# A change to a kernel

A Trainium2 kernel in raw Bass. Each change is traced through the code before it is run; then its result is given, and at the end why.

## The inputs

From the reference program:

~~~python
D_MODEL = 1024
BATCH = 1
SEQ = 256
DEPTH = 4
N_MIXERS = 3
FOX_HEADS = 16
FOX_HEAD_DIM = D_MODEL // FOX_HEADS
Q_BLOCK = 128
S5_GROUP = 16
S5_GROUPS = D_MODEL // S5_GROUP
S5_STATE = 64
SCAN_CHUNK = 128
POOL_WINDOWS = (2, 4, 8, 16)
POOL_GROUP = D_MODEL // len(POOL_WINDOWS)
D_FF = ((8 * D_MODEL + 3 * 256 - 1) // (3 * 256)) * 256
DN_ALPHA = (2.0 * DEPTH) ** 0.25
DN_BETA = (8.0 * DEPTH) ** -0.25
LN_EPS = 1e-5
N_FOX = (DEPTH + 2) // 3
N_S5 = (DEPTH + 1) // 3
N_POOL = DEPTH // 3
kernel_name = "fox_s5_pool_interleaved_deepnorm"
_drawn_inputs = setup_inputs
def setup_inputs(seed: int = 0) -> dict:
    key = jax.random.key(seed)
    ks = jax.random.split(key, 32)
    f32 = jnp.float32
    def nrm(k, shape, sc):
        return jax.random.normal(k, shape, f32) * sc
    d = D_MODEL
    a_im_base = math.pi * jnp.arange(S5_STATE, dtype=f32)
    return {
        "x": nrm(ks[0], (BATCH, SEQ, d), 1.0),
        "ln_g": 1.0 + nrm(ks[1], (DEPTH, 2, d), 0.02),
        "ln_b": nrm(ks[2], (DEPTH, 2, d), 0.02),
        "fox_w_qkv": nrm(ks[3], (N_FOX, d, 3 * d), d ** -0.5),
        "fox_w_f": nrm(ks[4], (N_FOX, d, FOX_HEADS), 0.1 * d ** -0.5),
        "fox_b_f": jax.random.uniform(ks[5], (N_FOX, FOX_HEADS), f32, 1.0, 6.0),
        "fox_w_o": nrm(ks[6], (N_FOX, d, d), DN_BETA * d ** -0.5),
        "s5_w_in": nrm(ks[7], (N_S5, d, d), d ** -0.5),
        "s5_a_re": -0.5 + nrm(ks[8], (N_S5, S5_GROUPS, S5_STATE), 0.01),
        "s5_a_im": a_im_base + nrm(ks[9], (N_S5, S5_GROUPS, S5_STATE), 0.01),
        "s5_log_dt": jax.random.uniform(ks[10], (N_S5, S5_GROUPS), f32, math.log(1e-3), math.log(1e-1)),
        "s5_b_re": nrm(ks[11], (N_S5, S5_GROUPS, S5_STATE, S5_GROUP), (2 * S5_GROUP) ** -0.5),
        "s5_b_im": nrm(ks[12], (N_S5, S5_GROUPS, S5_STATE, S5_GROUP), (2 * S5_GROUP) ** -0.5),
        "s5_c_re": nrm(ks[13], (N_S5, S5_GROUPS, S5_GROUP, S5_STATE), S5_STATE ** -0.5),
        "s5_c_im": nrm(ks[14], (N_S5, S5_GROUPS, S5_GROUP, S5_STATE), S5_STATE ** -0.5),
        "s5_d": nrm(ks[15], (N_S5, d), 1.0),
        "s5_w_glu": nrm(ks[16], (N_S5, d, 2 * d), DN_BETA * d ** -0.5),
        "s5_b_glu": nrm(ks[17], (N_S5, 2 * d), 0.02),
        "pool_w_in": nrm(ks[18], (N_POOL, d, d), d ** -0.5),
        "pool_w_grp": nrm(ks[19], (N_POOL, len(POOL_WINDOWS), POOL_GROUP, POOL_GROUP), POOL_GROUP ** -0.5),
        "pool_scale": 1.0 + nrm(ks[20], (N_POOL, d), 0.02),
        "pool_w_out": nrm(ks[21], (N_POOL, d, d), DN_BETA * d ** -0.5),
        "ffn_w1": nrm(ks[22], (DEPTH, d, D_FF), d ** -0.5),
        "ffn_w3": nrm(ks[23], (DEPTH, d, D_FF), d ** -0.5),
        "ffn_w2": nrm(ks[24], (DEPTH, D_FF, d), DN_BETA * D_FF ** -0.5),
    }
def setup_inputs(seed=0):
    import zlib
    import numpy as np
    out = dict(_drawn_inputs(seed))
    spreads = {}
    factors = {'fox_w_f': 37.087,
     's5_a_re': 64.0,
     's5_a_im': 64.0,
     's5_log_dt': 64.0,
     's5_b_re': 64.0,
     's5_b_im': 64.0,
     's5_c_re': 64.0,
     's5_c_im': 64.0,
     's5_b_glu': 28.294,
     'pool_scale': 76.324}
    for name, (base, spread) in spreads.items():
        noise = np.random.default_rng([zlib.crc32(name.encode()), seed]).standard_normal(out[name].shape)
        drawn = base * np.exp(spread * noise) if base else spread * noise
        out[name] = __import__('jax').numpy.asarray(drawn.astype(out[name].dtype))
    for name, factor in factors.items():
        out[name] = (out[name] * factor).astype(out[name].dtype)
    return out
~~~

## The kernel

This version passes the check below. Parts that the changes do not touch are left out, as marked.

~~~python
from contextlib import ExitStack
import numpy as np
import concourse.bass as bass
from concourse import mybir
F32 = mybir.dt.float32
F32R = mybir.dt.float32r
I32 = mybir.dt.int32
ALU = mybir.AluOpType
ACT = mybir.ActivationFunctionType
AX_X = mybir.AxisListType.X
P = 128
SEQ = 256
D = 1024
KC = D // P
TM = SEQ // P
HALF = 512
# ... lines 17 to 21 left out
GROUPS, GC, ST = 64, 16, 64
STEP = P // GC
NBLK = SEQ // STEP
# ... lines 25 to 37 left out
MIXERS = ("fox", "s5", "pool", "fox")
MIX_TILES = {"fox": T_FOX, "s5": T_S5, "pool": T_POOL}
C_ID = 0
C_PERM = C_ID + P
# ... lines 42 to 69 left out
def build(nc, t, layers=DEPTH, last_ffn=True):
    starts = []
    at = 0
    for l in range(layers):
        starts.append(at)
        at += MIX_TILES[MIXERS[l]] + T_FFN
    n_tiles = at
# ... lines 77 to 83 left out
        place, before, held = [], [], {}
# ... lines 85 to 104 left out
    place, before = ring()
    with ExitStack() as ctx:
        def sb(name, shape, dt=F32):
            return ctx.enter_context(nc.sbuf_tensor(name, shape, dt))
        def sem(name):
            return ctx.enter_context(nc.semaphore(name))
        def overlay(*specs):
            with ExitStack() as inner:
                return [inner.enter_context(nc.sbuf_tensor(n, s, d)) for n, s, d in specs]
        bank = [ctx.enter_context(nc.psum_tensor(f"bank{i}", [P, HALF], F32)) for i in range(8)]
        cst = sb("cst", [P, C_N])
        raw = sb("raw", [P, RAW, D])
        whi = sb("whi", [P, SPL, D], F32R)
        wlo = sb("wlo", [P, SPL, D], F32R)
        x_tm = sb("x_tm", [P, TM, D])
        with ExitStack() as inner:
            xboth = inner.enter_context(nc.sbuf_tensor("xboth", [P, KC, 2, SEQ], F32R))
        xhi, xlo = xboth[:, :, 0, :], xboth[:, :, 1, :]
        toepA = sb("toepA", [P, GROUPS // 2, P])
        silu = sb("silu", [P, SEQ])
        hval = sb("hval", [P, SEQ])
        with ExitStack() as inner:
            hhi = inner.enter_context(nc.sbuf_tensor("hhi", [P, 2, SEQ], F32R))
            hlo = inner.enter_context(nc.sbuf_tensor("hlo", [P, 2, SEQ], F32R))
        zg, = overlay(("zg", [HEADS, 4, SEQ], F32))
        turn_sb = sb("turn_sb", [P, 2, HALF])
        stats = sb("stats", [P, 2, 6])
# ... lines 132 to 134 left out
        with ExitStack() as inner:
            inner.enter_context(nc.sbuf_tensor("below_h3", [P, D + HALF], F32))
# ... lines 137 to 139 left out
        _, qa_late = overlay(("below_qa_late", [P, 3 * 2 * D], F32), ("qa_late", [KQ, HEADS, SEQ], F32))
        _, far_hi, far_lo = overlay(("below_far", [P, 4 * 2 * D], F32), ("far_hi", [P, D], F32R), ("far_lo", [P, D], F32R))
        slot = [sb(f"slot{i}", [P, 2 * D]) for i in range(5)]
# ... lines 143 to 153 left out
        ohi, olo = overlay(("ohi", [P, KC, SEQ], F32R), ("olo", [P, KC, SEQ], F32R))
        cosT, sinT = overlay(("cosT", [P, GROUPS, NBLK], F32), ("sinT", [P, GROUPS, NBLK], F32))
        sb("held", [P, 2 * KC * SEQ])
        ka, vt, sc, pT, ones, wf_hi, wf_lo = overlay(
# ... lines 158 to 161 left out
        _, qa_first = overlay(("below_qa_first", [P, EXT * D], F32), ("qa_first", [KQ, HEADS, SEQ], F32))
        ext, = overlay(("ext", [P, EXT, 2, D], F32R))
# ... lines 164 to 169 left out
        up_part = [cosT[:, 8 * i:8 * i + 8, :].rearrange("p g n -> p (g n)") for i in range(2)]
# ... lines 171 to 202 left out
        raw_landed = [sem(f"raw_landed{i}") for i in range(RAW)]
        w_hi, w_lo, w_used = sem("w_hi"), sem("w_lo"), sem("w_used")
        small_landed, cst_landed, prm_landed, id_landed = sem("small_landed"), sem("cst_landed"), sem("prm_landed"), sem("id_landed")
        qa0_rows = sem("qa0_rows")
        wfhi_sb, wflo_sb, gate_c, mag_ready = sem("wfhi_sb"), sem("wflo_sb"), sem("gate_c"), sem("mag_ready")
        later_landed, x_landed, bglu_landed = sem("later_landed"), [sem("x0_landed"), sem("x1_landed")], sem("bglu_landed")
        ones_set, bhi_sb, blo_sb = sem("ones_set"), sem("bhi_sb"), sem("blo_sb")
        up1_lo, up3_lo, up1_sum = sem("up1_lo"), sem("up3_lo"), sem("up1_sum")
        sub_done, zeros_set = sem("sub_done"), sem("zeros_set")
        var_ready, std_ready = sem("var_ready"), sem("std_ready")
        xn_ready = [sem("xn0_ready"), sem("xn1_ready")]
        up_ps, hT_ps = sem("up_ps"), sem("hT_ps")
        xnT_ready, xhi_ready, xT_ready = sem("xnT_ready"), sem("xhi_ready"), sem("xT_ready")
        gb_landed = sem("gb_landed")
        silu_ready = sem("silu_ready")
        h_ready, hhi_ready, hlo_ready = sem("h_ready"), sem("hhi_ready"), sem("hlo_ready")
        dve_own, act_own, pool_own = sem("dve_own"), sem("act_own"), sem("pool_own")
        stored = sem("stored")
        out_ready = [sem("out0_ready"), sem("out1_ready")]
        gate_ps, gate_z, gate_l, ka_rows, qa_rows = sem("gate_ps"), sem("gate_z"), sem("gate_l"), sem("ka_rows"), sem("qa_rows")
        v_sb, q_sb, k_sb = sem("v_sb"), sem("q_sb"), sem("k_sb")
        s_ps, s_sb, e_sb, p_sb = sem("s_ps"), sem("s_sb"), sem("e_sb"), sem("p_sb")
        pT_ps, pT_sb, o_ps, ohi_sb, olo_sb = sem("pT_ps"), sem("pT_sb"), sem("o_ps"), sem("ohi_sb"), sem("olo_sb")
        prm_act, prm_dve = sem("prm_act"), sem("prm_dve")
        lam_ready, zz_ready, bc_scaled, b0_copied, turns = sem("lam_ready"), sem("zz_ready"), sem("bc_scaled"), sem("b0_copied"), sem("turns")
        wb_ps, bt_sb, bt_made, m_ps, m_sb, m_d, m_st, zero_st, tables = (
            sem(n) for n in ("wb_ps", "bt_sb", "bt_made", "m_ps", "m_sb", "m_d", "m_st", "zero_st", "tables"))
        u_ps, ug0_sb, ug1_sb = sem("u_ps"), sem("ug0_sb"), sem("ug1_sb")
        tp_ld = [sem(f"tp_ld{j}") for j in range(4)]
        u0_sb, u1_sb, uT_ps, uT_sb = sem("u0_sb"), sem("u1_sb"), sem("uT_ps"), sem("uT_sb")
        u2_ld = [sem("u2_ld0"), sem("u2_ld1")]
        by_n_ps, by_n_sb = sem("by_n_ps"), sem("by_n_sb")
        st_ps, st_sb, sw_ps, rot_sb, g_sb, gw_ps, hs_sb = (sem(n) for n in ("st_ps", "st_sb", "sw_ps", "rot_sb", "g_sb", "gw_ps", "hs_sb"))
        y_ps, y_sb, yT_ps, yhi_sb, ylo_sb = (sem(n) for n in ("y_ps", "y_sb", "yT_ps", "yhi_sb", "ylo_sb"))
        glu_ps, sig_sb = sem("glu_ps"), sem("sig_sb")
        pads_zero = sem("pads_zero")
        pu_sb, pm_sb, phi_sb, plo_sb = sem("pu_sb"), sem("pm_sb"), sem("phi_sb"), sem("plo_sb")
        pg_ps, zhi_sb, zlo_sb = sem("pg_ps"), sem("zhi_sb"), sem("zlo_sb")
        ident = cst[:, C_ID:C_ID + P]
        sgn = cst[:, C_SGN:C_SGN + 1]
# ... lines 243 to 245 left out
        u_tm = slot[0][:, :].rearrange("p (m d) -> p m d", m=TM)
# ... lines 247 to 251 left out
        Ust, Ssb, Hs = g3(2), g3(3), g3(1)
        rotq, tmpq = turn_sb[:, 0, :], turn_sb[:, 1, :]
        rot3, tmp3 = (v.rearrange("p (g n) -> p g n", g=16) for v in (rotq, tmpq))
        BA, BB = (slot[1][:, i * D:(i + 1) * D].rearrange("p (g c) -> p g c", g=GROUPS) for i in range(2))
        CA, CB = (slot[3][:, i * D:(i + 1) * D].rearrange("p (g c) -> p g c", g=GROUPS) for i in range(2))
# ... lines 257 to 262 stand in the diff
        pool_u = [slot[1][:, i * 544:(i + 1) * 544].rearrange("p (h c) -> p h c", h=2) for i in range(2)]
        pool_s = [slot[1][:, 1088:1632].rearrange("p (h c) -> p h c", h=2), slot[3][:, 1024:1568].rearrange("p (h c) -> p h c", h=2)]
        pool_m = [slot[3][:, i * HALF:(i + 1) * HALF].rearrange("p (h c) -> p h c", h=2) for i in range(2)]
        pool_order = [6, 7, 4, 5, 2, 3, 0, 1]
        FIRST = [(wf[:, :, :, :], t["wf"]), (bf[:, :], t["bf"])]
# ... lines 268 to 275 left out
        def _(sp):
            sp.dma_start(cst[:, 0:P], t["consts"][:, 0:P]).then_inc(id_landed, 16)
            sp.dma_start(x_tm[:, 0, :], t["x"][0:P, :]).then_inc(x_landed[0], 16)
            for c in range(RAW):
                sp.dma_start(raw[:, c, :], t["w"][c]).then_inc(raw_landed[c], 16)
                if c == 1:
                    sp.dma_start(cst[:, P:], t["consts"][:, P:]).then_inc(cst_landed, 16)
                    for dst, src in FIRST:
                        sp.dma_start(dst, src).then_inc(small_landed, 16)
# ... lines 285 to 287 left out
            def u_moves(h):
                sp.wait_ge(u1_sb, h + 1)
                for j in (2 * h, 2 * h + 1):
                    sp.dma_start(U2[32 * j + 16:32 * j + 32, :, :], u_tm[:, 1, 256 * j:256 * j + 256]).then_inc(u2_ld[h], 16)
            def toep_moves(T0):
                sp.wait_ge(m_st, 16 * 64)
# ... lines 294 to 296 left out
                for j in (2, 3):
                    sp.wait_ge(by_n_ps, j)
                    toep_load(j)
                sp.wait_ge(by_n_ps, 4)
                for r in range(4):
                    at = r // 2 * D + r % 2 * HALF
                    sp.dma_start(bglu[32 * r:32 * r + 1, :], t["b_glu"][:, at:at + HALF]).then_inc(bglu_landed, 16)
# ... lines 304 to 309 left out
            def tile_at(c):
                for l in range(layers):
                    at = c - starts[l]
                    if MIXERS[l] == "pool" and at in range(MIX_TILES["pool"]):
                        return starts[l] + (pool_order + [KC + 1, KC + 2 + 6, KC + 2 + 7, KC] + [KC + 2 + k for k in pool_order[2:]])[at]
                    at = c - starts[l] - MIX_TILES[MIXERS[l]]
                    if at in range(T_FFN):
                        return c - at + ffn_order[at]
                return c
            for c in range(RAW, n_tiles):
                sp.wait_ge(w_lo, c - RAW + 1)
                for dst, src in LATER.get(c - KC - RAW, []):
                    sp.dma_start(dst, src).then_inc(later_landed, 16)
                if T1 <= c < T1 + KC:
                    h, k = (c - T1) // 4, T1 + 2 * ((c - T1) % 4)
                    sp.dma_start(raw[:, c % RAW, :].rearrange("p (k d) -> p k d", k=2),
                                 t["w"][k:k + 2, :, h * HALF:(h + 1) * HALF].rearrange("k p d -> p k d")).then_inc(raw_landed[c % RAW], 16)
# ... lines 327 to 334 left out
            sp.dma_start(t["out"][P:SEQ, 0:HALF], x_tm[:, 1, 0:HALF]).then_inc(stored, 16)
        @block.gpsimd
        def _(pool):
            pool.wait_ge(cst_landed, 16)
            own = [0]
            def step(ins):
                own[0] += 1
                ins.then_inc(pool_own, 1)
                pool.wait_ge(pool_own, own[0])
# ... lines 344 to 388 left out
            def s5_turns():
# ... lines 390 to 394 left out
                nc.gpsimd.memset(cosT[:, :, 0:1], 1.0)
                step(nc.gpsimd.memset(sinT[:, :, 0:1], 0.0))
                k = 1
                while k < NBLK:
# ... lines 399 to 401 left out
                    cmul(cosT[:, :, k:2 * k], sinT[:, :, k:2 * k], cosT[:, :, 0:k], sinT[:, :, 0:k], bc(a[0]), bc(a[1]), e1, e2)
# ... lines 403 to 408 left out
            for l in range(layers):
# ... lines 410 to 422 left out
                for k in range(2):
# ... lines 424 to 431 left out
                    if n == 1 and layers > 1:
                        pool.wait_ge(m_d, 1)
                        toep = t["toep"].rearrange("p (g n) -> p g n", g=GROUPS)
                        for s in range(STEP):
                            for j in range(4):
                                for h in range(2):
                                    pool.dma_start(toep[s * GC:(s + 1) * GC, 16 * j + 8 * h:16 * j + 8 * h + 8, s * GC:P],
                                                   Msb[h][32 * j:32 * j + GC, :, 0:P - s * GC]).then_inc(m_st, 16)
                    n += 1
        @block.scalar
        def _(act):
            nxt = [0]
            own = [0]
            def step(ins):
                own[0] += 1
                ins.then_inc(act_own, 1)
                act.wait_ge(act_own, own[0])
# ... lines 449 to 459 left out
            def hi_to(c):
                while nxt[0] <= min(c, n_tiles - 1):
                    hi(nxt[0])
                    nxt[0] += 1
# ... lines 464 to 475 left out
            def ln(n, ahead, table, last_gate=None):
# ... lines 477 to 487 left out
                hi_to(ahead)
# ... lines 489 to 493 left out
            def ffn(l, n):
# ... lines 495 to 498 left out
                def split_to(c):
                    hi_to(min(c, top))
# ... lines 501 to 506 left out
                def wide_silu(c, used1, between):
                    act.wait_ge(w_used, used1)
                    nc.scalar.copy(up_part[0], bank[4][:, SEQ:HALF]).then_inc(up1_lo, 1)
# ... lines 510 to 513 left out
                    nc.scalar.copy(up_part[1], bank[5][:, SEQ:HALF]).then_inc(up3_lo, 1)
# ... lines 515 to 528 left out
                def bt_block(b):
                    for i in range(2):
                        act.wait_ge(wb_ps, 2 * b + i + 1)
                        nc.scalar.copy(BT[:, 8 * b + 4 * i:8 * b + 4 * i + 4, :], bank[6 + i][:, :].rearrange("p (g n) -> p g n", g=4)).then_inc(bt_sb, 1)
                def m_half(h):
                    for i in range(2):
                        act.wait_ge(m_ps, 2 * h + i + 1)
                        nc.scalar.copy(Msb[h][:, 4 * i:4 * i + 4, :], bank[6 + i][:, :].rearrange("p (g n) -> p g n", g=4)).then_inc(m_sb, 1)
# ... lines 537 to 546 left out
                if s5_here:
                    act.wait_ge(bc_scaled, 1)
                    nc.scalar.copy(BTs[:, :, STEP - 1, :], BA).then_inc(b0_copied, 1)
# ... lines 550 to 556 left out
            def fox(l, f):
# ... lines 558 to 561 left out
                for c in range(KC):
                    hi_to(T0 + c + 2 + (AHEAD if l > 0 else 0))
# ... lines 564 to 567 left out
                    if l == 0 and c in (3, 4, 6, 7):
                        i = (3, 4, 6, 7).index(c)
                        ins = nc.scalar.copy(qa_of(0)[HD:KQ, 4 * i:4 * i + 4, :],
# ... lines 571 to 573 left out
                    if c == 5:
                        act.wait_ge(gate_c, f + 1)
                        nc.scalar.copy(ka[HD:KQ, :, :], zg[:, 0, :].unsqueeze(1).to_broadcast([HEADS, HEADS, SEQ])).then_inc(ka_rows, 1)
# ... lines 577 to 579 left out
                for j in range(2):
                    act.wait_ge(w_used, T0 + KC)
                    nc.scalar.copy(vt[:, 0, j * HALF:(j + 1) * HALF], bank[j][:, :]).then_inc(v_sb, 1)
                E1 = PAIRS * f
                E2 = HEADS * f
                for j in range(PAIRS + 2):
                    tq = T0 + KC + 2 * j
                    more = ahead_at(l, j)
                    if j == PAIRS:
                        hi_to(tq + 3 + more)
                    if j < PAIRS:
                        hi_to(tq + 2 + more)
                        act.wait_ge(w_used, tq + 1)
                        for s in range(2):
                            nc.scalar.copy(qa_of(f)[0:HD, 2 * j + s, :], bank[4][s * HD:(s + 1) * HD, 0:SEQ]).then_inc(q_sb, 1)
                        hi_to(tq + 3 + more)
                    if j >= 2:
                        for s in range(2):
# ... lines 598 to 600 left out
                            nc.scalar.copy(pT[:, s, :], bank[s][:, 0:3 * P]).then_inc(pT_sb, 1)
# ... lines 602 to 608 left out
                    if j >= 2:
                        act.wait_ge(o_ps, E1 + j - 1)
                        nc.scalar.copy(ohi[:, j - 2, :], bank[2 + j % 2][:, 0:SEQ]).then_inc(ohi_sb, 1)
                for c in range(KC - 1):
                    hi_to(min(T0 + KC + 2 * PAIRS + c + 2 + ahead_at(l, PAIRS + c), T0 + T_FOX + AHEAD - 1))
            def s5(l, n):
                T0 = starts[l]
                def u_out(h):
                    act.wait_ge(u_ps, h + 1)
                    nc.scalar.copy(u_tm[:, 0, h * HALF:(h + 1) * HALF], bank[2 * h][:, :]).then_inc(u0_sb, 1)
                    act.wait_ge(u0_sb, h + 1)
                    for j in (2 * h, 2 * h + 1):
                        act.dma_start(U2[32 * j:32 * j + 16, :, :], u_tm[:, 0, 256 * j:256 * j + 256]).then_inc(u2_ld[h], 16)
                def u_grouped(h):
                    act.wait_ge(u2_ld[h], 16 * 4)
                    q = slice(64 * h, 64 * h + 64)
                    nc.scalar.copy(Ugs[q, 0:8, :, :], U2s[q, 0:8, :, :]).then_inc(ug0_sb, 1)
                def u_turned(j):
                    act.wait_ge(uT_ps, j + 1)
                    nc.scalar.copy(Ust[:, 16 * j:16 * j + 16, :], bank[4 + j][:, :].rearrange("p (g n) -> p g n", g=16)).then_inc(uT_sb, 1)
# ... lines 629 to 637 stand in the diff
                    nc.scalar.activation(ys[:, 4 * b:4 * b + 4, :, :], ybank[b][:, :].rearrange("p (g s c) -> p g s c", g=4, s=STEP), ACT.Gelu_apprx_tanh).then_inc(y_sb, 1)
                def y_hi(b):
                    act.wait_ge(yT_ps, b + 1)
                    nc.scalar.copy(ohi[:, b, :].rearrange("p (n s) -> p n s", s=STEP),
                                   ytbank[b][:, 0:SEQ].rearrange("p (s n) -> p n s", s=STEP)).then_inc(yhi_sb, 1)
                hi_to(T0 + 5)
                u_out(0)
# ... lines 645 to 679 stand in the diff
                def gated(j, m):
                    nc.scalar.activation(slot[1][:, (2 * j + m) * HALF:(2 * j + m + 1) * HALF], bank[4 - 4 * j + 2 * m + 1][:, :], ACT.Sigmoid).then_inc(sig_sb, 1)
                for j in range(2):
                    for c in range(KC):
                        hi_to(min(T0 + KC + j * KC + c + 2 + j * min(c, AHEAD), T0 + T_S5 + AHEAD - 1))
# ... lines 685 to 698 left out
            def poolmix(l):
# ... lines 700 to 702 left out
                def p_high(p):
                    act.wait_ge(pm_sb, p + 1)
                    c = pool_order[2 * p]
                    nc.scalar.copy(ohi[:, c:c + 2, :], pool_m[p % 2]).then_inc(phi_sb, 1)
# ... lines 707 to 713 left out
                for i in range(KC):
                    p = i // 2
                    hi_to(T0 + i + 3 + AHEAD)
# ... lines 717 to 719 left out
                    nc.scalar.copy(pool_u[p % 2][:, i % 2, PADT:], bank[i % 2][:, 0:SEQ]).then_inc(pu_sb, 1)
# ... lines 721 to 724 left out
                hi_to(T0 + KC + 3 + AHEAD)
                p_high(KC // 2 - 1)
                hi_to(T0 + KC + 4 + AHEAD)
                for k in range(4, KC):
                    z_high(k)
                for c in range(KC + 2, KC + 2 + KC - 1):
                    hi_to(min(T0 + c + 2 + AHEAD, T0 + T_POOL + AHEAD - 1))
# ... lines 732 to 756 left out
            act.dma_start(t["out"][P:SEQ, HALF:D], x_tm[:, 1, HALF:D]).then_inc(stored, 16)
            act.wait_ge(stored, 16 * 3)
        @block.vector
        def _(dve):
# ... lines 761 to 763 left out
            def step(ins):
                own[0] += 1
                ins.then_inc(dve_own, 1)
                dve.wait_ge(dve_own, own[0])
            def mark(ins):
                own[0] += 1
                ins.then_inc(dve_own, 1)
# ... lines 771 to 775 left out
            def lo_to(c):
                while nxt[0] <= min(c, n_tiles - 1):
                    lo(nxt[0])
                    nxt[0] += 1
            def residual(n, m, j, src):
                if n > 0:
                    dve.wait_ge(xn_ready[m], 2 * n)
                cols = slice(j * HALF, (j + 1) * HALF)
                step(V.scalar_tensor_tensor(x_tm[:, m, cols], x_tm[:, m, cols], ALPHA, src, ALU.mult, ALU.add))
            def measure(m, j):
                mark(V.bn_stats(stats[:, j, :], x_tm[:, m, j * HALF:(j + 1) * HALF]))
# ... lines 787 to 791 left out
            def opening():
                lo_to(0)
                for b in range(4):
                    for m in range(TM):
                        low(-1, m, b)
                    if b in (1, 2):
                        lo_to(b)
            def ln(n, last_tile, ahead, glu=None):
                def summed(m, j):
                    if glu is not None:
                        if j == 1:
                            residual(n, m, j, glu(m, j))
# ... lines 804 to 813 left out
                def centred(m, j):
                    dve.wait_ge(var_ready, 2 * n + m + 1)
                    cols = slice(j * HALF, (j + 1) * HALF)
                    mark(V.scalar_tensor_tensor(x_tm[:, m, cols], x_tm[:, m, cols], mv[:, m, 0:1], gb[:, 0, cols], ALU.subtract, ALU.mult))
                def inverse(m):
                    dve.wait_ge(std_ready, TM * n + m + 1)
                    mark(V.reciprocal(rstd[:, m, :], std[:, m, :]))
                def shifted(m, j):
                    marked()
                    cols = slice(j * HALF, (j + 1) * HALF)
# ... lines 824 to 924 left out
            def fox(l, f):
# ... lines 926 to 948 left out
                for j in range(2):
                    V.tensor_copy(vt[:, 1, j * HALF:(j + 1) * HALF], bank[2 + j][:, :]).then_inc(v_sb, 1)
# ... lines 951 to 985 left out
                for c in range(KC - 1):
                    lo_to(min(T0 + KC + 2 * PAIRS + c + 2 + ahead_at(l, PAIRS + c), T0 + T_FOX + AHEAD - 1))
# ... lines 988 to 1038 left out
            def s5_scale(part):
# ... lines 1040 to 1043 left out
                if part == 0:
# ... lines 1045 to 1047 left out
                    mark(TT(wA, BB, zi, ALU.mult))
                if part == 1:
                    mark(TT(wB, BA, zi, ALU.mult))
                if part == 2:
                    marked()
                    mark(TT(BA, BA, zr, ALU.mult))
# ... lines 1054 to 1056 left out
                if part == 4:
                    mark(TT(BB, BB, zr, ALU.mult))
                if part == 5:
                    marked()
                    mark(TT(BB, BB, wB, ALU.subtract))
                if part == 6:
                    marked()
                    mark(V.tensor_scalar(slot[1][:, D:2 * D], slot[1][:, D:2 * D], sgn, None, ALU.mult))
                if part == 7:
                    mark(V.tensor_scalar(slot[3][:, 0:D], slot[3][:, 0:D], nsgn, None, ALU.mult))
                if part == 8:
                    mark(V.tensor_scalar(slot[3][:, D:2 * D], slot[3][:, D:2 * D], -1.0, None, ALU.mult))
            def s5_tables(i):
# ... lines 1070 to 1087 left out
                if i < 3 * blocks:
                    if part == 0:
                        mark(TT(BTs[:, gs, 0:7, :], pw(prb, 7), cw(BA, 7), ALU.mult))
                    if part == 1:
                        mark(TT(tW, pw(pib, 7), cw(BB, 7), ALU.mult))
                    if part == 2:
                        TT(BTs[:, gs, 0:7, :], BTs[:, gs, 0:7, :], tW, ALU.add).then_inc(bt_made, 1)
                else:
                    if part == 0:
                        if b * nb >= 48:
                            dve.wait_ge(turns, 1)
                        mark(TT(CT[:, gs, :, :], pw(prg, STEP), cw(CA, STEP), ALU.mult))
                    if part == 1:
                        mark(TT(tC, pw(pig, STEP), cw(CB, STEP), ALU.mult))
                    if part == 2:
# ... lines 1103 to 1105 left out
                        else:
                            mark(ins)
            def s5_diagonal():
                tD = slot[0][:, 0:SEQ].rearrange("p (g c) -> p g c", g=16)
                dve.wait_ge(tables, 1)
                mark(V.tensor_tensor(tD, dcol[:, :].unsqueeze(2).to_broadcast([P, 16, GC]),
# ... lines 1112 to 1114 left out
                mark(V.tensor_tensor(Msb[0][:, :, 0:GC], Msb[0][:, :, 0:GC], tD[:, 0:8, :], ALU.add))
                marked()
                V.tensor_tensor(Msb[1][:, :, 0:GC], Msb[1][:, :, 0:GC], tD[:, 8:16, :], ALU.add).then_inc(m_d, 1)
            def s5(l, n):
                T0 = starts[l]
                G = GROUPS
                def u_out(h):
                    dve.wait_ge(w_used, T0 + 4 * h + 4)
                    V.tensor_copy(u_tm[:, 1, h * HALF:(h + 1) * HALF], bank[2 * h + 1][:, :]).then_inc(u1_sb, 1)
                def u_grouped(h):
                    dve.wait_ge(u2_ld[h], 16 * 4)
                    q = slice(64 * h, 64 * h + 64)
                    V.tensor_copy(Ugs[q, 8:16, :, :], U2s[q, 8:16, :, :]).then_inc(ug1_sb, 1)
# ... lines 1128 to 1138 stand in the diff
                    q = slice(16 * j, 16 * j + 16)
                    dve.wait_ge(uT_ps, 4)
                    mark(V.memset(Hs[:, q, 0:1], 0.0))
                    step(V.tensor_tensor(rot3, Ssb[:, q, :], cosT[:, q, :], ALU.mult))
                    dve.wait_ge(gw_ps, j + 1)
                    step(V.tensor_tensor(tmp3, bank[j][:, :].rearrange("p (g n) -> p g n", g=16), sinT[:, q, :], ALU.mult))
                    V.tensor_tensor(Hs[:, q, 1:NBLK], rot3[:, :, 0:NBLK - 1], tmp3[:, :, 0:NBLK - 1], ALU.add).then_inc(hs_sb, 1)
                    dve.wait_ge(hs_sb, j + 1)
                def y_lo(b):
                    dve.wait_ge(yhi_sb, b + 1)
                    V.tensor_tensor(olo[:, b, :].rearrange("p (n s) -> p n s", s=STEP),
                                    ytbank[b][:, 0:SEQ].rearrange("p (s n) -> p n s", s=STEP),
                                    ohi[:, b, :].rearrange("p (n s) -> p n s", s=STEP).bitcast(F32), ALU.subtract).then_inc(ylo_sb, 1)
                lo_to(T0 + 5)
                u_out(0)
# ... lines 1154 to 1177 stand in the diff
                    y_lo(b)
                def glu(m, j):
                    dve.wait_ge(sig_sb, 2 * j + m + 1)
                    if j == 1:
                        if m == 0:
                            dve.wait_ge(sub_done, 3 * n + 2)
                        else:
                            dve.wait_ge(w_used, T0 + T_S5)
                    q = slice((2 * j + m) * HALF, (2 * j + m + 1) * HALF)
                    step(V.tensor_tensor(slot[3][:, q], bank[4 - 4 * j + 2 * m][:, :], slot[1][:, q], ALU.mult))
                    return slot[3][:, q]
                for j in range(2):
                    for c in range(KC):
                        lo_to(min(T0 + KC + j * KC + c + 2 + j * min(c, AHEAD), T0 + T_S5 + AHEAD - 1))
                    for m in range(TM):
                        if j == 0:
                            residual(n, m, 0, glu(m, 0))
                return glu
            def poolmix(l):
# ... lines 1197 to 1199 left out
                def sums_of(p):
# ... lines 1201 to 1216 left out
                    for h in range(2):
                        mark(V.tensor_tensor(pm[:, h, 0:r], s[:, h, PADT:PADT + r], cst[:, C_INV + 16 * w:C_INV + 16 * w + r], ALU.mult))
# ... lines 1219 to 1228 left out
                lo_to(T0 + 4 + AHEAD)
                sums_of(0)
                lo_to(T0 + 6 + AHEAD)
                sums_of(1)
                p_low(0)
                lo_to(T0 + 8 + AHEAD)
                sums_of(2)
                p_low(1)
                lo_to(T0 + 9 + AHEAD)
                z_low(0)
                z_low(1)
                lo_to(T0 + 10 + AHEAD)
                sums_of(3)
                p_low(2)
                lo_to(T0 + 11 + AHEAD)
# ... lines 1244 to 1246 left out
                lo_to(T0 + 12 + AHEAD)
                for k in range(4, KC):
                    z_low(k)
                for c in range(KC + 2, KC + 2 + KC - 1):
                    lo_to(min(T0 + c + 2 + AHEAD, T0 + T_POOL + AHEAD - 1))
# ... lines 1252 to 1258 left out
            for l in range(layers):
                kind = MIXERS[l]
                glu = None
# ... lines 1262 to 1264 left out
                elif kind == "s5":
                    glu = s5(l, n)
# ... lines 1267 to 1269 left out
                ln(n, end - 1, end + AHEAD, glu)
# ... lines 1271 to 1274 left out
        def _(pe):
            mm = nc.tensor.matmul
            def turn_x(n, m, pairs):
                for b in pairs:
# ... lines 1279 to 1286 left out
                    for q in range(2):
                        ins = nc.tensor.transpose(xn_at(n, m, b)[:, q * P:(q + 1) * P], x_tm[:, m, (2 * b + q) * P:(2 * b + q + 1) * P], ident)
                    ins.then_inc(xnT_ready, 1)
            def fm(c, dst, bhi, blo, chunks=None, w_at=None, n=None):
                chunks = list(range(KC)) if chunks is None else chunks
                w_at = (lambda i: slice(i * P, (i + 1) * P)) if w_at is None else w_at
                if n is not None:
                    for b in range(KC // 2):
                        pe.wait_ge(xhi_ready, nth(n, 1, b))
                        for kc in (2 * b, 2 * b + 1):
                            mm(dst, hi_of(c)[:, w_at(kc)], bhi[:, kc, :], start=(kc == 0), stop=False)
                            mm(dst, lo_of(c)[:, w_at(kc)], bhi[:, kc, :], start=False, stop=False)
                        pe.wait_ge(xT_ready, nth(n, 1, b))
                        for kc in (2 * b, 2 * b + 1):
                            ins = mm(dst, hi_of(c)[:, w_at(kc)], blo[:, kc, :], start=False, stop=(kc == KC - 1))
                    return ins
                for i, kc in enumerate(chunks):
                    wh, wl = hi_of(c)[:, w_at(i)], lo_of(c)[:, w_at(i)]
                    mm(dst, wh, bhi[:, kc, :], start=(i == 0), stop=False)
                    mm(dst, wh, blo[:, kc, :], start=False, stop=False)
                    ins = mm(dst, wl, bhi[:, kc, :], start=False, stop=(i == len(chunks) - 1))
                return ins
            def fm_wide(c, dst):
                def both(kc):
                    return mm(dst[:, :], hi_of(c)[:, kc * P:(kc + 1) * P], xboth[:, kc, :, :].rearrange("p a t -> p (a t)"), start=kc == 0, stop=kc == KC - 1)
                def low(kc):
                    return mm(dst[:, 0:SEQ], lo_of(c)[:, kc * P:(kc + 1) * P], xhi[:, kc, :], start=False, stop=False)
# ... lines 1314 to 1491 left out
            def fox(l, f, n):
                T0 = starts[l]
                E1, E2 = PAIRS * f, HEADS * f
                def gate_logits():
                    pe.wait_ge(xT_ready, 8 * (n + 1) + 8 if n >= 0 else 8)
                    pe.wait_ge(wflo_sb, f + 1)
                    for kc in range(KC):
                        mm(bank[4][0:HEADS, 0:SEQ], wf_hi[:, kc, :], xhi[:, kc, :], start=(kc == 0), stop=False)
                        mm(bank[4][0:HEADS, 0:SEQ], wf_hi[:, kc, :], xlo[:, kc, :], start=False, stop=False)
                        ins = mm(bank[4][0:HEADS, 0:SEQ], wf_lo[:, kc, :], xhi[:, kc, :], start=False, stop=(kc == KC - 1))
# ... lines 1502 to 1529 left out
                for j in range(PAIRS + 2):
# ... lines 1531 to 1549 left out
                    if j >= 2:
                        for s in range(2):
# ... lines 1552 to 1558 left out
                            for b in range(3):
                                ins = nc.tensor.transpose(bank[s][:, b * P:(b + 1) * P], sc[:, s, b * P:(b + 1) * P], ident)
                            ins.then_inc(pT_ps, 1)
                    if 1 <= j <= PAIRS:
# ... lines 1563 to 1570 left out
                        for s in range(2):
# ... lines 1572 to 1574 left out
                            mm(bank[6 + s][:, 0:P], qa_of(f)[:, h, 0:P], ka[:, h, 0:P], start=True, stop=True)
                            mm(bank[6 + s][:, P:3 * P], qa_of(f)[:, h, P:SEQ], ka[:, h, :], start=True, stop=True).then_inc(s_ps, 1)
                    if j >= 2:
# ... lines 1578 to 1580 left out
                        for s in range(2):
# ... lines 1582 to 1584 left out
                            mm(o[dst, 0:SEQ], vt[:, 0, h * HD:(h + 1) * HD], pT[:, s, 0:SEQ], start=True, stop=False)
                            ins = mm(o[dst, P:SEQ], vt[:, 1, h * HD:(h + 1) * HD], pT[:, s, SEQ:3 * P], start=False, stop=True)
# ... lines 1587 to 1595 left out
            def s5(l, n):
                T0 = starts[l]
                def u_half(i, m, ready=False):
# ... lines 1599 to 1603 left out
                    for k, kc in enumerate(kcs):
                        half = slice(k * HALF, (k + 1) * HALF)
                        mm(dst, xhi[:, kc, cols], hi_of(t)[:, half], start=(kc == 0), stop=False)
                        mm(dst, xhi[:, kc, cols], lo_of(t)[:, half], start=False, stop=False)
                    if ready:
                        pe.wait_ge(xT_ready, nth(n, m, i))
                    for k, kc in enumerate(kcs):
                        half = slice(k * HALF, (k + 1) * HALF)
                        ins = mm(dst, xlo[:, kc, cols], hi_of(t)[:, half], start=False, stop=(kc == KC - 1))
# ... lines 1613 to 1625 left out
                perm = cst[:, C_PERM:C_PERM + P]
                def states_by_n(j):
                    pe.wait_ge(uT_sb, j + 1)
                    for q in range(4):
                        for i in range(4):
                            g = 16 * j + 4 * q + i
                            ins = mm(bank[4 + j][32 * i:32 * i + 32, q * P:(q + 1) * P], Ust[:, g, :], BT[:, g, :],
                                     start=True, stop=True, tile_position=(0, 32 * i), skip_group_check=True)
                    ins.then_inc(by_n_ps, 1)
                def states(j):
                    pe.wait_ge(by_n_sb, j + 1)
                    if j % 2 == 0:
                        pe.wait_ge(u0_sb, j // 2 + 1)
                    else:
                        pe.wait_ge(u1_sb, j // 2 + 1)
                    for q in range(4):
                        at = j // 2 * HALF + q * P
# ... lines 1643 to 1650 stand in the diff
                def y_at(h, e, q):
                    return [(32 * h + 8 * p + 4 * e + q, ybank[2 * h + e][32 * p:32 * p + 32, q * P:(q + 1) * P], (0, 32 * p)) for p in range(4)]
                def within(h):
                    for j in (2 * h, 2 * h + 1):
                        pe.wait_ge(tp_ld[j], 16)
                    for e in range(2):
                        for q in range(4):
                            for g, dst, pos in y_at(h, e, q):
                                mm(dst, Ust[:, g, :], toep_of(g), start=(q == 0), stop=False, tile_position=pos, skip_group_check=True)
                def across(h):
                    pe.wait_ge(hs_sb, 2 * h + 2)
                    for e in range(2):
                        for q in range(4):
                            for g, dst, pos in y_at(h, e, q):
                                ins = mm(dst, Hs[:, g, :], CT[:, g, :, :].rearrange("p d c -> p (d c)"),
                                         start=False, stop=True, tile_position=pos, skip_group_check=True)
                        ins.then_inc(y_ps, 1)
                def y_turned(h):
                    pe.wait_ge(y_sb, 2 * h + 2)
                    for s in range(STEP):
                        for p in range(4):
                            ins = nc.tensor.transpose(ytbank[4 * h + p][:, s * NBLK:(s + 1) * NBLK],
                                                      ys2[32 * p:32 * p + 32, s, h * P:(h + 1) * P],
                                                      cst[32 * p:32 * p + 32, C_ID + 32 * p:C_ID + 32 * p + 32])
                            if s == STEP - 1:
                                ins.then_inc(yT_ps, 1)
                T1 = T0 + KC
                def bias(j, first):
                    for b in range(4):
                        r = slice(32 * (2 * (b % 2) + j), 32 * (2 * (b % 2) + j) + 1)
                        mm(bank[4 - 4 * j + b][:, :], one_row[r, :], bhi[r, :], start=first, stop=False)
                        mm(bank[4 - 4 * j + b][:, :], one_row[r, :], blo[r, :], start=False, stop=False)
                def glu(j, c):
                    pe.wait_ge(w_lo, T1 + j * KC + c + 1)
                    def done(m, ins):
                        if m == 0:
                            ins.then_inc(glu_ps, 1)
                    used(tm(T1 + j * KC + c, ohi[:, c, :], olo[:, c, :], bank[4 - 4 * j:8 - 4 * j], j == 0 and c == 0, j == 0 and c == KC - 1,
                            done if j == 0 and c == KC - 1 else None))
# ... lines 1690 to 1700 left out
                    u_tile(i)
                pe.wait_ge(ug0_sb, 1)
                pe.wait_ge(ug1_sb, 1)
                u_turned(0)
                u_turned(1)
# ... lines 1706 to 1738 stand in the diff
                    if c == 6:
                        pe.wait_ge(blo_sb, 1)
                        bias(0, False)
                    glu(0, c)
                bias(1, True)
                for c in range(KC - 3):
                    glu(1, c)
# ... lines 1746 to 1748 left out
            def poolmix(l, n):
# ... lines 1750 to 1759 left out
                def group(at, gi, k):
                    pe.wait_ge(plo_sb, 4 - gi)
                    for e in range(2):
                        if k + e >= 4:
                            pe.wait_ge(zlo_sb, k + e - 3)
                        ins = fm(T0 + at, bank[4 + (k + e) % 4][:, 0:SEQ], ohi, olo, chunks=[2 * gi, 2 * gi + 1],
# ... lines 1766 to 1770 left out
                def outer(at, k):
                    q = pool_order[k]
                    pe.wait_ge(zlo_sb, k + 1)
                    pe.wait_ge(w_lo, T0 + at + 1)
                    used(tm(T0 + at, xhi[:, q, :], xlo[:, q, :], bank[0:4], k == 0, False))
# ... lines 1776 to 1810 left out
def _pack(w):
# ... lines 1812 to 1817 left out
    for l, kind in enumerate(MIXERS):
# ... lines 1819 to 1829 left out
        elif kind == "s5":
            for kc in range(KC):
                tm(w["s5_w_in"][i], kc)
            for j in range(2):
                for kc in range(KC):
                    rows = w["s5_w_glu"][i][kc * P:(kc + 1) * P]
                    tiles.append(np.concatenate([rows[:, j * HALF:(j + 1) * HALF], rows[:, D + j * HALF:D + (j + 1) * HALF]], 1))
# ... lines 1837 to 1892 left out
~~~

## The check

Each version is built for the chip and then run in the instruction-level simulator with its race detector on. The run must end, and the outputs must be finite and agree with the reference within bounds. A version can fail by a data race, a semaphore race, a deadlock, NaN or inf, wrong values, a read of memory that it has not written, or a refusal by the build. The simulator fills memory that was never written with NaN and refuses most reads of bytes that still belong to an earlier tile. The race detector takes semaphore waits and drains, with what follows from them, as order. Queue order serves between TensorE's matmuls and transposes, except in the row-tile case below; on another engine it does not order a compute instruction's write after an earlier compute instruction's read, whatever the distance. It also counts as data races, when nothing orders them, two engines on one PSUM bank and 32-partition quadrant, reads included; two matmuls from different row tiles of one tiling mode into one bank and quadrant; and two Pool instructions in which different Q7 cores both read or both write the same 16 partitions, the cores being counted from each operand's start partition. A wait on an engine's compute instruction covers its earlier compute instructions. Most reads of SBUF or PSUM bytes last written under another tensor's name are refused, padding included.

## Change 1, to the kernel above

~~~diff
--- before.py
+++ after.py
@@ -257,6 +257,7 @@
         ys2 = slot[4][:, :].rearrange("p (s d) -> p s d", s=STEP)
         turn_t = CT[:, 48:64, :, :].rearrange("p (h g) s c -> p h (g s c)", h=2)
         ybank = [bank[4], bank[5], bank[0], bank[1]]
+        sw_bank = [bank[6], bank[7], bank[6], bank[2]]
         ytbank = bank[4:8] + bank[0:4]
         BTs = BT[:, :, :].rearrange("p g (s c) -> p g s c", s=STEP)
         PADT = 16
@@ -629,9 +630,6 @@
                 def states_by_n(j):
                     act.wait_ge(by_n_ps, j + 1)
                     nc.scalar.copy(u_tm[:, j % 2, j // 2 * HALF:(j // 2 + 1) * HALF], bank[4 + j][:, :]).then_inc(by_n_sb, 1)
-                def states(j):
-                    act.wait_ge(st_ps, j + 1)
-                    nc.scalar.copy(Ssb[:, 16 * j:16 * j + 16, :], bank[j][:, :].rearrange("p (g n) -> p g n", g=16)).then_inc(st_sb, 1)
                 ys = ys2.rearrange("p s (g c) -> p g s c", g=16)
                 def gelu(b):
                     act.wait_ge(y_ps, b + 1)
@@ -645,35 +643,31 @@
                 hi_to(T0 + 7)
                 u_grouped(0)
                 u_out(1)
+                hi_to(T0 + 8)
                 u_turned(0)
                 u_turned(1)
-                hi_to(T0 + 9)
                 states_by_n(0)
                 states_by_n(1)
-                states(0)
-                states(1)
-                hi_to(T0 + 10)
+                hi_to(T0 + 9)
                 u_grouped(1)
                 u_turned(2)
                 u_turned(3)
                 nc.scalar.preload_act_table(ACT.Gelu_apprx_tanh)
-                act.wait_ge(m_st, 16 * 64)
                 states_by_n(2)
                 states_by_n(3)
-                states(2)
-                states(3)
+                hi_to(T0 + 10)
                 gelu(0)
                 gelu(1)
                 for b in range(0, 4):
                     y_hi(b)
-                gelu(2)
-                gelu(3)
-                hi_to(T0 + KC + 4)
+                hi_to(T0 + KC + 5)
                 act.wait_ge(w_used, T0 + KC)
                 act.wait_ge(ones_set, 1)
                 nc.scalar.activation(one_row, ones_row, ACT.Copy)
                 act.wait_ge(bglu_landed, 16 * 4)
                 nc.scalar.activation(bhi, bglu, ACT.Copy).then_inc(bhi_sb, 1)
+                gelu(2)
+                gelu(3)
                 for b in range(4, 8):
                     y_hi(b)
                 nc.scalar.preload_act_table(ACT.Sigmoid)
@@ -1128,11 +1122,13 @@
                 def turned(j):
                     q = slice(16 * j, 16 * j + 16)
                     c = slice(HALF * j, HALF * (j + 1))
-                    dve.wait_ge(st_sb, j + 1)
-                    step(V.tensor_tensor(rot3, Ssb[:, q, :], cosT[:, q, :], ALU.mult))
+                    dve.wait_ge(st_ps, j + 1)
+                    mark(V.tensor_tensor(rot3, bank[j][:, :].rearrange("p (g n) -> p g n", g=16), cosT[:, q, :], ALU.mult))
                     dve.wait_ge(sw_ps, j + 1)
-                    step(V.tensor_tensor(tmp3, bank[j][:, :].rearrange("p (g n) -> p g n", g=16), sinT[:, q, :], ALU.mult))
+                    step(V.tensor_tensor(tmp3, sw_bank[j][:, :].rearrange("p (g n) -> p g n", g=16), sinT[:, q, :], ALU.mult))
                     step(V.tensor_tensor(rotq, rotq, tmpq, ALU.subtract))
+                    if j == 2:
+                        dve.wait_ge(m_st, 16 * 64)
                     V.tensor_tensor_scan(slot[3][:, c], dec[:, c], rotq, 0.0, ALU.mult, ALU.add).then_inc(g_sb, 1)
                     dve.wait_ge(g_sb, j + 1)
                 def turned_back(j):
@@ -1154,24 +1150,28 @@
                 lo_to(T0 + 7)
                 u_grouped(0)
                 u_out(1)
-                lo_to(T0 + 9)
+                lo_to(T0 + 8)
                 V.memset(ones_row, 1.0).then_inc(ones_set, 1)
                 dve.wait_ge(by_n_ps, 1)
                 dec3 = dec.rearrange("p (g n) -> p g n", g=G)
                 step(V.tensor_copy(dec3, mag8[:, :].unsqueeze(2).to_broadcast([P, G, NBLK])))
                 step(V.memset(dec3[:, :, 0:1], 0.0))
+                turned(0)
                 u_grouped(1)
-                turned(0)
                 turned(1)
                 turned_back(0)
                 turned_back(1)
                 turned(2)
-                turned(3)
-                turned_back(2)
-                turned_back(3)
+                lo_to(T0 + 9)
                 for b in range(0, 4):
                     y_lo(b)
+                lo_to(T0 + 10)
+                turned(3)
+                lo_to(T0 + 11)
+                turned_back(2)
                 lo_to(T0 + KC + 4)
+                turned_back(3)
+                lo_to(T0 + KC + 5)
                 dve.wait_ge(bhi_sb, 1)
                 V.tensor_tensor(blo, bglu, bhi.bitcast(F32), ALU.subtract).then_inc(blo_sb, 1)
                 for b in range(4, 8):
@@ -1643,8 +1643,11 @@
                         ins = nc.tensor.transpose(bank[j][:, q * P:(q + 1) * P], u_tm[:, j % 2, at:at + P], ident)
                     ins.then_inc(st_ps, 1)
                 def swapped(j):
-                    pe.wait_ge(st_sb, j + 1)
-                    mm(bank[j][:, :], perm, slot[3][:, j * HALF:(j + 1) * HALF], start=True, stop=True).then_inc(sw_ps, 1)
+                    for q in range(4):
+                        at = j // 2 * HALF + q * P
+                        src = u_tm[:, j % 2, at:at + P].rearrange("p (h s) -> p h s", h=2)[:, ::-1, :]
+                        ins = nc.tensor.transpose(sw_bank[j][:, q * P:(q + 1) * P], src, ident)
+                    ins.then_inc(sw_ps, 1)
                 def swapped_back(j):
                     pe.wait_ge(g_sb, j + 1)
                     mm(bank[j][:, :], perm, slot[3][:, j * HALF:(j + 1) * HALF], start=True, stop=True).then_inc(gw_ps, 1)
@@ -1706,33 +1709,35 @@
                 states_by_n(0)
                 states_by_n(1)
                 states(0)
+                swapped(0)
                 states(1)
-                swapped(0)
                 swapped(1)
+                swapped_back(0)
                 pe.wait_ge(ug0_sb, 2)
                 pe.wait_ge(ug1_sb, 2)
                 u_turned(2)
+                states_by_n(2)
+                swapped_back(1)
                 u_turned(3)
-                swapped_back(0)
-                states_by_n(2)
                 states_by_n(3)
-                swapped_back(1)
                 states(2)
+                swapped(2)
+                within(0)
                 states(3)
-                swapped(2)
+                across(0)
+                pe.wait_ge(g_sb, 3)
+                y_turned(0)
                 swapped(3)
-                within(0)
-                across(0)
-                y_turned(0)
+                pe.wait_ge(ylo_sb, 4)
+                glu(0, 0)
+                within(1)
+                glu(0, 1)
+                pe.wait_ge(g_sb, 4)
                 swapped_back(2)
-                within(1)
                 swapped_back(3)
                 across(1)
-                pe.wait_ge(ylo_sb, 4)
-                glu(0, 0)
-                glu(0, 1)
+                glu(0, 2)
                 y_turned(1)
-                glu(0, 2)
                 glu(0, 3)
                 pe.wait_ge(ylo_sb, KC)
                 for c in range(4, KC):
~~~

### Trace

1. Hunks in order.
   - New `sw_bank = [bank[6], bank[7], bank[6], bank[2]]`.
   - ACT `states(j)` is deleted, and with it every `st_sb` increment.
   - ACT order: `hi_to` targets move, the `m_st` wait goes, and bias preparation comes before `gelu(2)`, `gelu(3)`.
   - DVE `turned` reads `bank[j]` and `sw_bank[j]` in PSUM, and waits `m_st` at j == 2.
   - DVE order: turned, turned_back, `lo_to` and y_lo are interleaved differently.
   - PE `swapped(j)` becomes four transposes of a half-reversed `u_tm` view into `sw_bank[j]`.
   - PE order is rearranged, with new waits `g_sb` 3 and 4.

2. Does anything still wait on `st_sb`? Its printed waits were in DVE `turned` and PE `swapped`; both are replaced. DVE now waits `st_ps` j+1, which PE `states(j)` increments.

3. Is the swap the same value? `states_by_n` puts `[n, state]` blocks of 128 states into `u_tm`. `states` transposes them, giving state on the partition. Reversing the two 64-wide halves of the free axis before transposing exchanges partitions 0-63 with 64-127. ST is 64, so this is the exchange that a matmul with a plain half-swapping `perm` makes. The contents of C_PERM are left out; a sign in it would change values, and only its name speaks for a pure permutation.

4. Is the operand legal? `src` is `[128, 2, 64]` with block step -64, unit inner step, and partitions from dim 0. The Trainium skill, on SBUF operands, says every later dim is an element step along the partition, and here each stays in the row. Whether the transpose builder accepts a three-dim input for a two-dim output is not printed. The output `[128, 128]` is one 512-byte part of a bank, all fp32. DVE `rot3` and `tmp3` each take one PSUM and one SBUF input, within the one-PSUM-input limit.

5. Bank 6, trip by trip.
   - swapped(0) follows states(0), which waits `by_n_sb` 1. That ACT copy comes after the earlier ACT reads of banks 6 and 7 (bt_block and m_half among them).
   - turned(0) reads bank 6 and then increments `g_sb` to 1.
   - u_turned(2) rewrites bank 6 after swapped_back(0), which waits `g_sb` 1.
   - states_by_n(2) waits `uT_sb` 3, the ACT read.
   - swapped(2) follows states(2), which waits `by_n_sb` 3.
   - y_turned(0) writes banks 4-7 after `pe.wait_ge(g_sb, 3)`, so turned(2) has left bank 6.

   No gap is left.

6. Bank 7: swapped(1) writes it and turned(1) reads it, ending at `g_sb` 2. swapped_back(1) waits that before u_turned(3) rewrites bank 7. states_by_n(3) is read by ACT with `by_n_sb` 4, which states(3) waits before y_turned(0).

7. Banks 0-3.
   - swapped_back(0) writes bank 0 after `g_sb` 1, when turned(0) has read bank 0. Bank 1 is alike with `g_sb` 2.
   - swapped(3) writes bank 2 after `g_sb` 3, so turned(2) has read states(2).
   - turned(3) reads banks 3 and 2, and `pe.wait_ge(g_sb, 4)` stands before swapped_back(2) rewrites bank 2.
   - within(1) writes banks 0 and 1; across(0) already waited `hs_sb` 2, so turned_back(0) and (1) have read them.
   - y_turned(1) writes banks 0-3 after `y_sb` 4 and the `hs_sb` 4 of across(1).
   - While turned(3) runs, glu(0,0), within(1) and glu(0,1) use banks 4-7, 0 and 1, apart from 2 and 3.

8. Does the deleted ACT `m_st` wait leave something open? `u_tm` was fully overwritten by u_out before it in the old order, so slot 0 is not what it kept. The old states(2) wrote slot 3 from column 1024; now the first such write is the scan at j == 2, `slot[3][:, 1024:1536]`, directly behind the new DVE wait for 1024. The scan for j == 3 follows. Scans 0 and 1 touch columns 0-1023, which old states(0) and (1) wrote with no `m_st` wait. `gelu(0)` writes slot 4 after `y_ps` 1, behind within(0), which waits `tp_ld`; SP issues those loads after `m_st` 1024. Closed by that chain.

9. Same-engine order in `turned`: `mark(rot3)` is not waited, but the following `step(tmp3)` waits the own counter past both, before `rotq` is read. The next rot3 write comes after `g_sb` and, where a turned_back lies between, after `hs_sb`. CA and CB reads by DVE lie before several steps.

10. The `ones_row` memset moves from behind `lo_to(T0 + 9)` to behind `lo_to(T0 + 8)`. Could u tiles still be reading aliased bytes? `u_out(1)` on DVE waits `w_used` T0+8 before it, so all eight are finished.

11. Deadlock over weight splits. SPL is left out. The old ACT `hi_to(T0 + 10)` stood before `states_by_n(2)`, with only tiles to T0+7 usable, so SPL is at least 3; take 3.
    - DVE lo(10) before turned(3) needs tile 7: done.
    - lo(11) before turned_back(2) needs tile 8, glu(0,0), which PE issues before its `g_sb` 4 wait.
    - lo(12) before turned_back(3) needs tile 9, glu(0,1), also ahead of that wait.
    - ACT `hi_to(T0 + 13)` before gelu(2) needs tile 10, glu(0,2). That follows across(1), which needs `hs_sb` 4, which needs lo(12) and so hi(12), which needs only tile 9.
    - y_turned(1) needs gelu(3) and comes after glu(0,2).

    The chain is acyclic with nothing to spare at SPL 3.

12. Other waits. glu(0,0) needs tile 8 low and `ylo_sb` 4. DVE reaches y_lo(0..3) after turned(2) and lo(9); ACT gives `yhi_sb` after hi(10), which needs tile 7. glu(0,1) needs lo(9), glu(0,2) lo(10), glu(0,3) lo(11), all issued. SP stops at `by_n_ps` 4; PE reaches it with ACT asking only for hi(9) and DVE lo(8), less than before. u_grouped(1) on DVE now follows turned(0), whose `st_ps` 1 and `sw_ps` 1 precede PE's `ug1_sb` 2 wait.

13. Bias rows earlier: could bhi or one_row lie over bytes that across(1) reads? At SPL 3, hi(13) waits glu(0,2), after across(1) in PE order, and bglu still lands behind `by_n_ps` 4. DVE blo comes after lo(13) alike. The overlay of these rows is not printed. Copy between Gelu calls is safe for tables, since the Trainium skill, on ScalarE activation tables, places copy in every set.

14. Weighing: bank reuse and the slot 3 guard close on printed waits, and the split chain closes with SPL taken as 3. The riskiest new access is swapped(3) into bank 2, closed by `pe.wait_ge(g_sb, 3)` before it and `pe.wait_ge(g_sb, 4)` after it. What remains is the reversed three-dim transpose operand and the unseen C_PERM. The forecast is a pass.

Verdict before the run: it passes the check (chance of passing: 77 in 100).

### Result

The version was refused by the build.

~~~text
AssertionError: matmul: the stationary operand (lhsT) lowers to [[2048, 128], [-64, 2], [1, 64]], which must be a [K, M] pattern with exactly one free dimension (got 3 dims including the partition dim); slice or rearrange lhsT so its free dims merge (the compiler back end: "RHS AP can only have one free dimension")
  line 1274, in build: @block.tensor
  line 1811, in _: s5(l, n)
  line 1712, in s5: swapped(0)
  line 1649, in swapped: ins = nc.tensor.transpose(sw_bank[j][:, q * P:(q + 1) * P], src, ident)
~~~

## Trying a fix

The build refuses the stationary operand of the first `swapped(0)` transpose. In `nc.tensor.transpose(sw_bank[j][:, q * P:(q + 1) * P], src, ident)` the data `src` is lhsT. Its pattern is [2048, 128] for the partitions, then [-64, 2] and [1, 64]. The change's `[:, ::-1, :]` reverses two 64-wide halves: the walk is columns 64 to 127, then 0 to 63, which no single step describes, so the free dimensions cannot merge. Step 4 left this acceptance open. A repair can load each half with one free dimension and place it in the other partition half of `sw_bank[j]`. Two identity matmuls per block do that, with `sw_ps` raised on the last. Going back to `perm` would bring back the SBUF copy of the states that the change removes. No other printed stationary operand is reversed.

~~~diff
--- before.py
+++ after.py
@@ -1646,6 +1646,7 @@
                     for q in range(4):
                         at = j // 2 * HALF + q * P
-                        src = u_tm[:, j % 2, at:at + P].rearrange("p (h s) -> p h s", h=2)[:, ::-1, :]
-                        ins = nc.tensor.transpose(sw_bank[j][:, q * P:(q + 1) * P], src, ident)
+                        for h in range(2):
+                            src = u_tm[:, j % 2, at + (1 - h) * ST:at + (2 - h) * ST]
+                            ins = mm(sw_bank[j][h * ST:(h + 1) * ST, q * P:(q + 1) * P], src, ident, start=True, stop=True)
                     ins.then_inc(sw_ps, 1)
                 def swapped_back(j):
~~~

Each stationary operand is now [128, 64] with unit step, and h = 0 and 1 fill partitions 0-63 and 64-127 from the opposite columns. All 128 partitions and 512 columns are written before `sw_ps` rises. Both halves use all contraction rows, so no different row tiles meet in one bank. `fox` appears to place 64-row outputs likewise. The risks are a sign inside the unseen C_PERM, which would give wrong values, and a schedule fault that the refusal hid. A pass is somewhat more likely than not. Chance of passing: 62 in 100.

The patched version passed the check.

The run confirms that one-run operands build and that the plain exchange of halves gives values within the bounds; the patched version was not run on a chip. The patch cures the fault and adds no wait. Each swap gives up its four transpose instructions for eight identity matmuls, two per block, while `sw_bank` and the reordered schedule stay. The forecast's doubt about a sign in C_PERM did not show as wrong values.

## Why change 1 failed

A TensorE transpose is a matmul: the Trainium skill, on TensorE, gives it as `out = in.T @ identity`, which makes the data the stationary operand. The rule of exactly one free dimension comes from the message. Two free dimensions merge only where the outer step equals the inner step times the inner count. Here that would be 64, and the reversal makes the outer step -64. Before the change, `swapped` passed `perm` as the stationary operand and the states as the moving one, so no reversed view reached `lhsT`.

On a chip. The build refuses this version, so no program exists and nothing reaches a chip.

The trace in hindsight. Step 4 went wrong. It wrote out the pattern rightly, with "block step -64", then tested it only against the SBUF rule on partitions and rows. That rule bounds where an operand points, not how many free dimensions a stationary operand may have. It also framed the doubt as a three-dim input against a two-dim output, whereas the limit that the message reports is on the free dimensions of `lhsT`. Step 14 carried the doubt into a forecast of a pass.

The printed code gave a pointer. Printed stationary operands such as `Ust[:, g, :]` and `u_tm[:, j % 2, at:at + P]` have a single free run, so `src` was a new kind of operand. Asking whether -64 and 1 merge would have isolated it.

Step 3's doubt about the forward swap is answered by the patched version, which uses the same plain half exchange and has values within the bounds. The refused build never reached the bank and semaphore steps. The patched version keeps that bank reuse and passes.

To carry over. When a change feeds a reversed or regrouped view to a TensorE transpose, or to a matmul as `lhsT` without a DoubleRow `perf_mode`, treat it as the stationary operand and write out its lowered steps and counts: the free dimensions must merge into one, and a negative block step over a forward run does not.
